# A change to a kernel

A Trainium2 kernel in Tile. Each change is traced through the code before it is run; then its result is given, and at the end why.

## The inputs

From the reference program:

~~~python
D_MODEL = 1024
BATCH = 1
SEQ = 512
DEPTH = 1
DEC_BATCH = 1
DEC_SEQ = 512
PAST_LEN = 128
N_HEADS = 16
N_KV_HEADS = 4
HEAD_DIM = 64
Q_PER_KV = N_HEADS // N_KV_HEADS
WINDOW = 128
BLOCK = 128
N_BUCKETS = 32
MAX_DISTANCE = 128
ATTN_Q = N_HEADS * HEAD_DIM
ATTN_KV = N_KV_HEADS * HEAD_DIM
NEG_INF = -1e30
SSM_WIDTH = D_MODEL
SSM_GROUP = 16
SSM_GROUPS = SSM_WIDTH // SSM_GROUP
SSM_STATE = 64
N_DIR = 2
DT_MIN = 0.001
DT_MAX = 0.1
D_FF = 4 * D_MODEL
EPS = 1e-6
IN_SPLITS = (ATTN_Q, ATTN_Q + ATTN_KV, ATTN_Q + 2 * ATTN_KV,
             ATTN_Q + 2 * ATTN_KV + SSM_WIDTH,
             ATTN_Q + 2 * ATTN_KV + SSM_WIDTH + D_MODEL)
IN_COLS = ATTN_Q + 2 * ATTN_KV + SSM_WIDTH + 2 * D_MODEL
kernel_name = "hybrid_s5_window_gqa_encoder"
_drawn_inputs = setup_inputs
def setup_inputs(seed: int = 0) -> dict:
    key = jax.random.key(seed)
    ks = jax.random.split(key, 24)
    nrm = jax.random.normal
    f32 = jnp.float32
    G, P, C = SSM_GROUPS, SSM_STATE, SSM_GROUP
    lam_im_base = jnp.broadcast_to(jnp.pi * jnp.arange(P, dtype=f32), (DEPTH, N_DIR, G, P))
    return {
        "x_prompt": nrm(ks[0], (BATCH, SEQ, D_MODEL), f32),
        "x_sample": nrm(ks[1], (DEC_BATCH, DEC_SEQ, D_MODEL), f32),
        "rel_table": 0.2 * nrm(ks[2], (N_BUCKETS, N_HEADS), f32),
        "ln1": 1.0 + 0.02 * nrm(ks[3], (DEPTH, D_MODEL), f32),
        "w_in": nrm(ks[4], (DEPTH, D_MODEL, IN_COLS), f32) * D_MODEL ** -0.5,
        "q_gain": 1.0 + 0.02 * nrm(ks[5], (DEPTH, HEAD_DIM), f32),
        "k_gain": 1.0 + 0.02 * nrm(ks[6], (DEPTH, HEAD_DIM), f32),
        "sink": 0.5 * nrm(ks[7], (DEPTH, N_HEADS), f32),
        "lam_re": -0.5 + 0.01 * nrm(ks[8], (DEPTH, N_DIR, G, P), f32),
        "lam_im": lam_im_base + 0.01 * nrm(ks[9], (DEPTH, N_DIR, G, P), f32),
        "log_dt": jax.random.uniform(ks[10], (DEPTH, N_DIR, G), f32,
                                     math.log(DT_MIN), math.log(DT_MAX)),
        "b_re": nrm(ks[11], (DEPTH, N_DIR, G, P, C), f32) * (2.0 * C) ** -0.5,
        "b_im": nrm(ks[12], (DEPTH, N_DIR, G, P, C), f32) * (2.0 * C) ** -0.5,
        "c_re": nrm(ks[13], (DEPTH, N_DIR, G, C, P), f32) * (2.0 * P) ** -0.5,
        "c_im": nrm(ks[14], (DEPTH, N_DIR, G, C, P), f32) * (2.0 * P) ** -0.5,
        "d_skip": nrm(ks[15], (DEPTH, SSM_WIDTH), f32),
        "w_glu": nrm(ks[16], (DEPTH, D_MODEL, D_MODEL), f32) * D_MODEL ** -0.5,
        "b_glu": 0.01 * nrm(ks[17], (DEPTH, D_MODEL), f32),
        "w_out": nrm(ks[18], (DEPTH, D_MODEL, D_MODEL), f32) * D_MODEL ** -0.5,
        "ln2": 1.0 + 0.02 * nrm(ks[19], (DEPTH, D_MODEL), f32),
        "w_up": nrm(ks[20], (DEPTH, D_MODEL, D_FF), f32) * D_MODEL ** -0.5,
        "w_down": nrm(ks[21], (DEPTH, D_FF, D_MODEL), f32) * D_FF ** -0.5,
    }
def setup_inputs(seed=0):
    import zlib
    import numpy as np
    out = dict(_drawn_inputs(seed))
    spreads = {}
    factors = {'rel_table': 4.861,
     'ln1': 8.0,
     'q_gain': 8.0,
     'k_gain': 8.0,
     'sink': 8.0,
     'lam_re': 64.0,
     'lam_im': 19.862,
     'log_dt': 160.856,
     'b_re': 38.84,
     'b_im': 39.208,
     'c_re': 37.603,
     'c_im': 39.056,
     'b_glu': 64.0,
     'ln2': 8.66}
    for name, (base, spread) in spreads.items():
        noise = np.random.default_rng([zlib.crc32(name.encode()), seed]).standard_normal(out[name].shape)
        drawn = base * np.exp(spread * noise) if base else spread * noise
        out[name] = __import__('jax').numpy.asarray(drawn.astype(out[name].dtype))
    for name, factor in factors.items():
        out[name] = (out[name] * factor).astype(out[name].dtype)
    return out
~~~

## The kernel

This version passes the check below. Parts that the changes do not touch are left out, as marked.

~~~python
import math
from contextlib import ExitStack
import numpy as np
import concourse.bass as bass
import concourse.tile as tile
from concourse import mybir
from concourse.masks import make_identity
from concourse._compat import with_exitstack
F32 = mybir.dt.float32
F32R = mybir.dt.float32r
I32 = mybir.dt.int32
AF = mybir.ActivationFunctionType
ALU = mybir.AluOpType
AX = mybir.AxisListType
P = 128
D = 1024
SEQ = 512
NTOK = 1024
NT = NTOK // P
KT = D // P
NSEQ = 2
HALF = 512
CB = 256
N_HEADS = 16
N_KV = 4
G = 4
HD = 64
BLOCK = 128
NB = SEQ // BLOCK
# ... lines 30 to 36 left out
T = 8
NCHUNK = SEQ // T
# ... lines 39 to 47 left out
U_BLK, GA_BLK, GS_BLK = 0, 8, 16
# ... lines 49 to 55 left out
def hybrid_layer(ctx, tc, x, xT, rel, onehot, early, w_qkv, w_ug, q_gain, k_gain, sink,
                 b_re, b_im, c_re, c_im, d_skip, w_glu, b_glu, w_out, ln2, w_up, w_down, out):
    nc = tc.nc
    V, S, PE, GP, SP = nc.vector, nc.scalar, nc.tensor, nc.gpsimd, nc.sync
# ... lines 60 to 62 left out
    dram = ctx.enter_context(tc.tile_pool(name="dram", bufs=1, space=DRAM))
# ... lines 64 to 81 left out
    ga_scr = dram.tile([KT, P, NTOK], F32, name="ga_scr")
    gs_scr = dram.tile([KT, P, NTOK], F32, name="gs_scr")
    mix_scr = dram.tile([KT, P, NTOK], F32, name="mix_scr")
    x1_scr = dram.tile([NTOK, D], F32, name="x1_scr")
    a_scr = dram.tile([7, P, NPAIR, HALF], F32, name="a_scr")
    rs_scr = dram.tile([NSEQ, N_HEADS, HALF], F32, name="rs_scr")
# ... lines 88 to 101 left out
    class Gate:
# ... lines 103 to 113 left out
        def multiply(self, n):
            for i in range(self.k, min(self.k + n, 6 * KT)):
                s, (k, p) = i // (3 * KT), divmod(i % (3 * KT), 3)
                if i % (3 * KT) == 0:
                    self.ps[s] = acc()
                PE.matmul(self.ps[s], self.w[p == 2][:, k, :], hT[s][p == 1][:, k, :],
                          start=i % (3 * KT) == 0, stop=i % (3 * KT) == 3 * KT - 1)
            self.k += n
        def evacuate(self, s):
            if s == 0:
                self.sg = evp.tile([P, NTOK], F32, tag="ev", name="sg")
# ... lines 125 to 148 left out
    evp_cm = tc.tile_pool(name="evp", bufs=2)
    evp = evp_cm.__enter__()
# ... lines 151 to 177 left out
    def column_in(n):
        src = w_ug[U_BLK + n] if n < KT else w_ug[GA_BLK + n - KT]
# ... lines 180 to 189 left out
        for fn in owed[:n]:
            fn()
        del owed[:n]
    def u_steps(c):
# ... lines 194 to 198 left out
        def step(s, k):
            if s + k == 0:
                up.append(evp.tile([P, T, NSEQ, NCHUNK], F32, tag="ev", name="up"))
# ... lines 202 to 209 left out
    def gate_steps(n):
        gate = gates[n]
# ... lines 212 to 226 left out
    with tc.tile_pool(name="xin", bufs=2, reuse_waits="tile") as xin, tc.tile_pool(name="ssmc", bufs=1) as sc:
# ... lines 228 to 236 left out
        rows, columns, first_w = {}, {}, []
# ... lines 238 to 241 left out
        def x_columns(s, k0=0, k1=KT):
            for k in range(k0, k1):
                columns[s, k] = xin.tile([P, HALF], F32, tag="xc", name="xc", bufs=8)
                SP.dma_start(columns[s, k], xT[k, :, s * HALF:(s + 1) * HALF])
        for c in range(2):
            first_w.append((xin.tile([P, KT, P], F32, tag="uw_raw", name="uw_raw"),
# ... lines 248 to 270 left out
        def exp_exact(dst, src):
# ... lines 272 to 276 left out
            V.scalar_tensor_tensor(r, n, -LN2_LO, r, op0=ALU.mult, op1=ALU.add)
            V.tensor_scalar(q, r, 1.0 / 5040.0, 1.0 / 720.0, op0=ALU.mult, op1=ALU.add)
            V.tensor_mul(q, q, r)
            for cf in (1.0 / 120.0, 1.0 / 24.0, 1.0 / 6.0, 0.5, 1.0):
                V.scalar_tensor_tensor(q, q, cf, r, op0=ALU.add, op1=ALU.mult)
            V.tensor_scalar_add(q, q, 1.0)
            bits = sc.tile([P, GROUPS], I32, tag="ex_i", name="ex_i")
            V.tensor_scalar(bits, n, 127.0, 8388608.0, op0=ALU.add, op1=ALU.mult)
# ... lines 285 to 293 left out
        def row_root(t):
# ... lines 295 to 298 left out
            GP.tensor_scalar_add(ss, ss, EPS)
            GP.tensor_tensor(root[t], ss, neg_half[:, 0:1], op=ALU.pow)
        def scaled(s, k):
            xn = xin.tile([P, HALF], F32, tag="rn_xn", name="rn_xn", bufs=3)
            hi, lo = [q[:, k, :] for q in hT[s]]
            V.scalar_tensor_tensor(xn, columns[s, k], ln1_sb[:, k:k + 1], spread_ps[s], op0=ALU.mult, op1=ALU.mult)
            S.copy(hi, xn)
            if k % 2:
                return lambda: GP.tensor_tensor(lo, xn, hi.bitcast(F32), op=ALU.subtract)
# ... lines 308 to 326 left out
        w_los.append(dve_owed.pop())
        u_w = [w for raw, w in first_w] + [weights[2]]
        out_ps = {}
        ups = [xin.tile([P, T, NSEQ, NCHUNK], F32, tag="up", name="up", bufs=3) for c in range(3)]
        def u_out(c, s):
            S.copy(ups[c][:, :, s, :], out_ps[c, s].rearrange("p (k t) -> p t k", t=T))
        def angles():
            yield lambda: V.tensor_mul(ang, li, dt)
            yield lambda: V.tensor_scalar(kk, ang, 1.0 / (2.0 * math.pi), ROUND_MAGIC, op0=ALU.mult, op1=ALU.add)
            yield lambda: V.tensor_scalar_add(kk, kk, -ROUND_MAGIC)
            for part in (TWO_PI_1, TWO_PI_2, TWO_PI_3):
                yield lambda: V.scalar_tensor_tensor(ang, kk, -part, ang, op0=ALU.mult, op1=ALU.add)
# ... lines 339 to 344 left out
        def first_power():
# ... lines 346 to 348 left out
            V.tensor_scalar(sh, sh, -2.0, 1.0, op0=ALU.mult, op1=ALU.add)
            V.tensor_mul(pr[:, 1, :], mag, sh)
            V.tensor_mul(pi[:, 1, :], mag, sn)
        for s in range(NSEQ):
            for c in range(3):
                out_ps[c, s] = (tps, tps, sps, sps, acc, lambda: ps_o.tile([P, 512], F32, tag="po", name="po"))[s * 3 + c]()
            for k in range(KT):
                if k + 1 < KT:
                    owed.append(scaled(s, k + 1))
                elif s == 0:
                    owed.append(scaled(1, 0))
# ... lines 360 to 365 left out
                if s == 0 and k < 2:
                    w_los.append(weight_half(*first_w[k], 1))
                if s == 0 and k == 2:
                    second.pop(0)()
                    w_los.append(dve_owed.pop())
# ... lines 371 to 387 left out
                if s == 1 and k in (2, 5):
                    pay(cast_owed, 1)
                    w_los.append(dve_owed.pop())
                order = [(p, c) for p in (0, 2, 1) for c in range(3)]
                if s + k == 0:
                    order.append(order.pop(5))
# ... lines 394 to 396 left out
        for fn in w_los:
            fn()
# ... lines 399 to 418 left out
        for pl, src in ((1, pr), (0, pi)):
            sv = src.rearrange("p n (q g) -> p n q g", g=SG)
# ... lines 421 to 443 left out
        S.copy(a8s[:, 0], pr[:, 8, None, :, None].to_broadcast([P, 2, GROUPS, NSEQ]))
        for ri in range(2):
            S.activation(a8s[:, 1, ri], pi[:, 8, :, None].to_broadcast([P, GROUPS, NSEQ]), AF.Copy, scale=(1.0, -1.0)[ri])
        pay(act_owed)
        pay(dve_owed)
        ev, bv = [q.rearrange("p n q r g -> p (n q) r g") for q in (e2, b2)]
        V.tensor_sub(e_s.rearrange("p n (q g) -> p (n q) g", g=SG), ev[:, :, 1], ev[:, :, 0])
# ... lines 451 to 453 left out
    if True:
        h = hp.tile([P, NCHUNK, 2, GROUPS, NSEQ], F32, name="h")
        GP.memset(h[:, 0], 0.0)
        with tc.tile_pool(name="ssmt", bufs=2) as sp:
            coefs, made, u_in, turned, lag_ks = {}, {}, {}, {}, {}
            def coefficients(c):
# ... lines 460 to 468 left out
                for dst, src in ((bk, bb), (ck, cx)):
                    re, im = [src[:, i].rearrange("p (q g) c -> p q (g c)", g=SG) for i in range(2)]
                    d0, d1 = [dst[:, :, i].rearrange("p q g c -> p q (g c)") for i in range(2)]
                    if src is bb:
                        V.scalar_tensor_tensor(d0, re, -1.0, im, op0=ALU.mult, op1=ALU.subtract)
                        V.tensor_sub(d1, im, re)
                    else:
                        V.tensor_sub(d0, re, im)
                        V.scalar_tensor_tensor(d1, re, -1.0, im, op0=ALU.mult, op1=ALU.subtract)
# ... lines 478 to 498 left out
            def tables(q):
# ... lines 500 to 504 left out
                made[q] = bpre, ctab
            def table_out(q):
                SP.dma_start(ct_scr[:, q].rearrange("p r g n -> p (r g n)"), made[q][1].rearrange("p r g n c -> p (r g n c)"))
            def inputs_in(q, gp):
                u_sb = u_in[q, gp] = sp.tile([P, SH, NSEQ * NCHUNK], F32, tag="u_sb", name="u_sb")
                g0 = q * SG + gp * SH
                SP.dma_start(u_sb, u_scr[g0 // 8][:, :, g0 % 8:g0 % 8 + SH].rearrange("t c g k -> (t c) g k"))
            def turn(q, gp):
                bm = turned[gp] = sp.tile([P, 2, SH, P], F32, tag="bm", name="bm")
                ps = tps()
                for i in range(4):
                    PE.transpose(ps[:, i * P:(i + 1) * P],
                                 made[q][0][:, i // SH, gp * SH + i % SH].rearrange("p t c -> p (t c)"), ident)
# ... lines 518 to 529 left out
            def lags(q):
                ks = lag_ks[q] = sp.tile([48, SG, 9, CH], F32, tag="ks", name="ks", bufs=1)
                ctab = made[q][1]
# ... lines 533 to 543 left out
                GP.tensor_tensor(dg[32:48], dd[32:48, g0:g0 + SG, None].to_broadcast([16, SG, CH]),
                                 ident[32:48, None, 32:48].to_broadcast([16, SG, CH]), op=ALU.mult)
                GP.tensor_tensor(ks[32:48, :, 8, :], ks[32:48, :, 8, :], dg[32:48], op=ALU.add)
# ... lines 547 to 598 left out
        for t in range(T):
            GP.dma_start(toep_scr[t], lag_scr[:, :, 7 - t:15 - t, :].rearrange("c g l n -> c g (l n)"))
        ssmb_cm.__exit__(None, None, None)
        coef_cm.__exit__(None, None, None)
    def head_rms(ps, pool):
        psv = ps.rearrange("p (h d) -> p h d", h=G)
        sq = pool.tile([P, G, HD], F32, tag="sq", name="sq", bufs=1)
        S.activation(sq, psv, AF.Square, scale=HD ** -0.5)
        def power():
            ms = small.tile([P, G], F32, tag="ms", name="ms")
            V.reduce_sum(ms, sq, axis=AX.X)
            rq = small.tile([P, G], F32, tag="rq", name="rq")
            GP.tensor_scalar_add(ms, ms, EPS)
            GP.tensor_tensor(rq, ms, neg_half[:, 0:G], op=ALU.pow)
            return psv, rq
        return power
    class Block:
        def __init__(self, src, homes, pool_low=False):
            self.pool_low, self.src, self.homes, self.w, self.raws = pool_low, src, homes, [], {}
        def load(self, i):
            self.raws[i] = cpool.tile([P, 2, CB], F32, tag="c_raw", name="w_raw")
            SP.dma_start(self.raws[i], self.src[:, i * 2:i * 2 + 2, :])
        def piece(self, i):
            if i % 2 == 0:
                pool, tags = self.homes[i // 2]
                self.w.append([pool.tile([P, KT // 2, CB], F32R, tag=tag, name=name) for tag, name in zip(tags, ("w_hi", "w_lo"))])
# ... lines 625 to 630 left out
            if self.pool_low:
                return lambda: GP.tensor_tensor(lo[:, sl, :], raw, hi[:, sl, :].bitcast(F32), op=ALU.subtract)
            return lambda: V.tensor_sub(lo[:, sl, :], raw, hi[:, sl, :].bitcast(F32))
        def multiply(self, ps, act, col, i0, i1):
            for i in range(i0, min(i1, 3 * KT)):
                k, p = divmod(i, 3)
                PE.matmul(ps, act[p == 2][:, k, col:col + P], self.w[k // 4][p == 1][:, k % 4, :],
                          start=i == 0, stop=i == 3 * KT - 1)
    w_g, g_ps = {}, {}
    def column_parts(m, at_once=True):
# ... lines 641 to 652 left out
        for i in range(2):
            load(i)
            subs.append(part(i))
        return w, subs
    class Column:
        def __init__(self, m):
            self.m, self.i, self.ps = m, 0, {}
        def multiply(self, n):
            for i in range(self.i, min(self.i + n, 6 * KT)):
                s, (k, p) = i // (3 * KT), divmod(i % (3 * KT), 3)
                if k + p == 0:
                    self.ps[s] = acc()
                PE.matmul(self.ps[s], w_g[self.m][p == 2][:, k, :], y_part(s, int(p == 1), k),
                          start=k + p == 0, stop=k == KT - 1 and p == 2)
            self.i += n
# ... lines 668 to 676 left out
    kn = knp.tile([P, NT, N_KV, HD], F32, name="kn")
    w_k = Block(w_qkv[K_BLK], [(knp, ("x_hi", "x_lo")), column])
    w_v = Block(w_qkv[V_BLK], [column, (evp, ("ev", "ev"))])
    with tc.tile_pool(name="ssmo", bufs=2, reuse_waits="tile") as sp:
        def bias_in():
            rel_sb = sp.tile([N_BUCKETS + 1, N_HEADS], F32, tag="st", name="rel_sb", bufs=3)
            GP.memset(rel_sb, NEG_INF)
# ... lines 684 to 687 left out
        def bias_out(rel_sb, oh_sb):
            ps = tps()
            PE.matmul(ps[0:N_HEADS, :], rel_sb, oh_sb, start=True, stop=True)
            ln_sb = sp.tile([N_HEADS, LINE], F32, tag="st", name="ln_sb", bufs=3)
            S.copy(ln_sb, ps[0:N_HEADS, :])
            GP.dma_start(line_one, ln_sb)
            GP.dma_start(line_scr, line_one[:, None, :].to_broadcast([N_HEADS, P, LINE]))
        def scan_step(i):
            tt = sp.tile([P, 2, 2, GROUPS, NSEQ], F32, tag="ysb", name="tt")
            V.tensor_mul(tt.rearrange("p d r g s -> p d (r g s)"),
                         h[:, i].rearrange("p r g s -> p (r g s)")[:, None].to_broadcast([P, 2, 2 * GROUPS * NSEQ]),
# ... lines 699 to 729 left out
        def tables_in(q):
            g0 = q * SH
            u_sb = sp.tile([P, SH, NSEQ * NCHUNK], F32, tag="u_sb", name="u_sb", bufs=5)
# ... lines 733 to 738 left out
        def turn_states(q):
            g0 = q * SH
            st = states[q] = sp.tile([P, 2, SH, NSEQ, NCHUNK], F32, tag="st", name="st", bufs=3)
# ... lines 742 to 759 left out
        def gelu(q):
            if q % 2 == 0:
                outs["y"] = sp.tile([P, SI, NSEQ * NCHUNK], F32, tag="ysb", name="ysb")
# ... lines 763 to 770 left out
        for n, gate in enumerate(late):
            for s in range(NSEQ):
                for i in range(3):
                    work.append((lambda gate=gate: gate.multiply(8),
                                 (lambda gate=gate, s=s: gate.evacuate(s)) if i == 2 else None))
        key_rows, owed_k = [], []
        def key_mm(t, i0, i1):
            if i0 == 0:
                key_rows.append(acc()[:, 0:CB])
            w_k.multiply(key_rows[t], hT[t // 4], t % 4 * P, i0, i1)
        def key_end(t):
# ... lines 782 to 785 left out
            owed_k.append(scale)
        for t in range(NT):
            for i in range(2):
                work.append((lambda t=t, i=i: key_mm(t, i * 12, i * 12 + 12),
# ... lines 790 to 798 left out
        with ordered:
            V.tensor_scalar_mul(gain_q, gain_q, HD ** -0.5)
            V.tensor_scalar_mul(nsink, nsink, -1.0)
            done = 0
            for q in range(NQ):
# ... lines 804 to 810 left out
                for fn in ready:
                    nxt = fn()
                    if callable(nxt):
                        owed_k.append(nxt)
                until = (q + 1) * len(work) // NQ
                for mm, end in work[done:until]:
# ... lines 817 to 819 left out
                done = until
# ... lines 821 to 823 left out
            while owed_k:
                ready, owed_k[:] = owed_k[:], []
                for fn in ready:
                    nxt = fn()
                    if callable(nxt):
                        owed_k.append(nxt)
# ... lines 830 to 833 left out
    va = vap.tile([P, NT, N_KV, P], F32R, name="va")
    w_q0 = Block(w_qkv[Q_BLK], [(knp, ("x_hi", "x_lo")), column])
    wyp_cm = tc.tile_pool(name="wyp", bufs=1, reuse_waits="tile")
    wyp = wyp_cm.__enter__()
    with tc.tile_pool(name="att", bufs=2, reuse_waits="tile") as ap:
        steps = [(j, sq) for j in range(N_KV) for sq in range(NSEQ)]
        weights, keys, queries, biases = {0: w_q0}, {}, {}, {}
        def weight_pieces(j):
            weights[j] = Block(w_qkv[Q_BLK + j], [(wyp, ("y_hi", "y_lo")) if j % 2 else (knp, ("x_hi", "x_lo")), column], True)
            return [(lambda i=i: weights[j].load(i), lambda i=i: weights[j].piece(i)) for i in range(4)]
        def load_biases(j, h=None):
            biases.setdefault(j, [])
            for h in (range(G) if h is None else (h,)):
                bias = ap.tile([P, 3 * BLOCK], F32, tag="bias", name="bias", bufs=5)
                SP.dma_start(bias, bass.AP(line_scr.tensor, line_scr.offset + (j * G + h) * P * LINE + BLOCK - 1,
                                           [[LINE - 1, P], [1, 3 * BLOCK]]))
                biases[j].append(bias)
        def key_copies(j, sq):
            kd = ap.tile([P, 4, 2, HD], F32, tag="qn", name="kd")
            GP.tensor_copy(kd, kn[:, sq * 4:sq * 4 + 4, j, None, :].to_broadcast([P, 4, 2, HD]))
            return kd
        def key_turn(j, sq, kd):
            kh = ap.tile([P, HALF], F32R, tag="kh", name="kh")
            kl = ap.tile([P, HALF], F32R, tag="kl", name="kl")
            keys[j, sq] = (kh, kl)
# ... lines 859 to 861 left out
            queries[j, sq] = ap.tile([P, G, HALF], F32R, tag="qa", name="qa")
            return (lambda: S.activation(kh, ps, AF.Copy, scale=gain_k),
                    lambda: V.scalar_tensor_tensor(kl, ps, gain_k, kh.bitcast(F32), op0=ALU.mult, op1=ALU.subtract))
        class Tile:
            def __init__(self, j, sq, t):
                self.key, self.t, self.k, self.qn = (j, sq), t, 0, None
                self.ps = acc()[:, 0:CB]
            def project(self, n):
                (j, sq), col = self.key, self.t * P
                weights[j].multiply(self.ps, hT[sq], col, self.k, self.k + n)
                self.k += n
            def square(self):
                self.psv = self.ps.rearrange("p (h d) -> p h d", h=G)
                self.sq = ap.tile([P, G, HD], F32, tag="sq", name="sq", bufs=1)
                S.activation(self.sq, self.psv, AF.Square, scale=HD ** -0.5)
            def power(self):
                ms = small.tile([P, G], F32, tag="ms", name="ms")
                V.reduce_sum(ms, self.sq, axis=AX.X)
                self.rq = small.tile([P, G], F32, tag="rq", name="rq")
                GP.tensor_scalar_add(ms, ms, EPS)
                GP.tensor_tensor(self.rq, ms, neg_half[:, 0:G], op=ALU.pow)
# ... lines 883 to 896 left out
            def high(self):
                for src, gain, hi, lo in self.sides():
                    S.activation(hi, src, AF.Copy, scale=gain)
            def low(self):
                for src, gain, hi, lo in self.sides():
                    V.scalar_tensor_tensor(lo, src, gain, hi.bitcast(F32), op0=ALU.mult, op1=ALU.subtract)
        class Unit:
            def __init__(self, j, sq, qb, sums, ya):
                self.j, self.sq, self.qb, self.sums, self.ya = j, sq, qb, sums, ya
                self.k0, self.k1 = max(qb - 1, 0), min(qb + 2, NB)
# ... lines 907 to 909 left out
                GP.tensor_copy(self.p[:, :, 0], nsink[:, j * G:(j + 1) * G])
                self.nmx = small.tile([P, G], F32, tag="nmx", name="nmx")
                self.s, self.pt, self.hl = {}, {}, {}
            def scores(self, h):
                ps = self.s[h] = sps()
                qs = queries[self.j, self.sq][:, h, self.qb * P:(self.qb + 1) * P]
                for i, kk in enumerate(keys[self.j, self.sq]):
                    PE.matmul(ps[:, 0:self.nk], qs, kk[:, self.k0 * P:self.k1 * P], start=i == 0, stop=i == 1)
            def largest(self, h):
                hh, b0 = self.j * G + h, (self.k0 - self.qb + 1) * P
# ... lines 920 to 922 left out
            def exp(self, h):
                p = self.p[:, h, 0:1 + self.nk]
                S.activation(p, p, AF.Exp, bias=self.nmx[:, h:h + 1], scale=-1.0,
                             accum_out=self.sums[:, h, self.qb:self.qb + 1])
# ... lines 927 to 934 left out
            def low(self, i):
                pl = ap.tile([P, 512], F32R, tag="pl", name="pl")
                V.tensor_sub(pl, self.pt[i], self.hl[i][0].bitcast(F32))
                self.hl[i].append(pl)
            def value(self, i, part):
                if i == 0 and part == 0:
                    self.po = ps_o.tile([P, 512], F32, tag="po", name="po")
                vv = va[:, self.sq * 4 + self.k0 + i, self.j, :]
# ... lines 943 to 946 left out
            def add(self):
                pov = self.po[0:64].rearrange("p (m e t) -> p m e t", m=2, e=2)
                olv = self.ol.rearrange("p (m e) t -> p m e t", m=2)
                for e in range(2):
                    V.tensor_add(self.ya[e * 64:(e + 1) * 64, :, self.qb * P:(self.qb + 1) * P], pov[:, :, e], olv[:, :, e])
        class Divide:
            def __init__(self, j, sq, sums, ya, last=False):
                self.j, self.sq, self.sums, self.ya, self.last = j, sq, sums, ya, last
                self.queue = GP if last else SP
            def invert(self):
                self.rs = small.tile([P, G * NB], F32, tag="rsum", name="rsum", bufs=2)
                V.reciprocal(self.rs, self.sums.rearrange("p h b -> p (h b)"))
            def turn(self):
                j, sq = self.j, self.sq
                pt = tps()
                PE.transpose(pt[0:G * NB, 0:P], self.rs, ident)
# ... lines 963 to 979 stand in the diff
            psv = ps.rearrange("p (h d) -> p h d", h=N_KV)
            S.copy(va[:, t, :, 0:HD], psv)
            V.tensor_sub(va[:, t, :, HD:P], psv, va[:, t, :, 0:HD].bitcast(F32))
        def entry():
# ... lines 984 to 1011 left out
        def y_in(m, home):
            yr = home if isinstance(home, bass.AP) else home[0].tile([P, T, NSEQ, NCHUNK], F32, tag=home[1], name="yr")
# ... lines 1014 to 1017 left out
        def y_low(m, s):
            lo, hi = [y_part(s, i, m).rearrange("p (t k) -> p t k", t=T) for i in (1, 0)]
            GP.tensor_tensor(lo, y_rows[m][:, :, s, :], hi.bitcast(F32), op=ALU.subtract)
        def first_column(k, seqs=range(NSEQ)):
# ... lines 1022 to 1027 left out
        def pieces_of(i):
            if i == 0:
                return weight_pieces(1)
            if i == len(steps) - 2:
                w_g[0], subs = column_parts(0, False)
                return subs
            if i % 2 == 1:
                pending[:] = weight_pieces(i // 2 + 2) if i // 2 + 2 < N_KV else []
# ... lines 1036 to 1039 left out
        y_rows, made = [], None
# ... lines 1041 to 1043 left out
        ap.tile([P, 2, HALF], F32, tag="ya", name="ya")
        loads_in_order = tc.manual_schedule(engines={mybir.EngineType.SP})
        loads_in_order.__enter__()
        if True:
            rows = entry()
            for i, (j, sq) in enumerate(steps):
                nxt = steps[i + 1] if i + 1 < len(steps) else None
                sums = small.tile([P, G, NB], F32, tag="sm", name="sm", bufs=2)
                ya = ap.tile([P, 2, HALF], F32, tag="ya", name="ya")
                extra = pieces_of(i)
                last = i == len(steps) - 1
                if i == len(steps) - 2:
                    y_tiles = [[[t_[:, 0:4, :], t_[:, 4:8, :]] for t_ in slot(slot_a)]]
                if i == len(steps) - 1:
                    y_rows += [y_in(2 + n, home) for n, home in enumerate(((wyp, "y_hi"), (wyp, "y_lo"), (cpool, "c_hi"), (cpool, "c_lo")))]
                    pair = ap.tile([P, 2, T, NSEQ, NCHUNK], F32, tag="qa", name="yr_pair")
                    y_rows += [y_in(6 + n, pair[:, n]) for n in range(2)]
                for qb in range(NB):
                    if extra:
                        extra[0][0]()
                    t = {(0, 1): 0, (0, 2): 1, (0, 3): 2, (1, 2): 3, (1, 3): 4, (2, 2): 5, (2, 3): 6, (3, 3): 7}.get((i, qb))
                    if t is not None:
                        SP.dma_start(y2_scr[:, :, t, :].rearrange("g c k -> c g k"), y_scr[t])
                    if i == len(steps) - 2 and qb == 1:
# ... lines 1068 to 1074 stand in the diff
                    new_biases = (lambda h: load_biases(nxt[0], h)) if nxt and qb == NB - 1 and sq == 1 else nop
                    new_biases(0)
                    cur.scores(0)
                    cur.largest(0)
                    new_biases(1)
# ... lines 1080 to 1082 left out
                    if last and qb:
                        y_high(2 * qb, 1, V.tensor_copy)
# ... lines 1085 to 1088 left out
                    if last and qb == 1:
# ... lines 1090 to 1092 left out
                    if last and qb:
                        for s in range(NSEQ):
                            y_low(2 * qb, s)
# ... lines 1096 to 1098 left out
                    if last and not qb:
# ... lines 1100 to 1104 left out
                    if last:
                        if qb == 0:
                            first_column(0, (0,))
                            first_column(1, (0,))
                        elif qb == 1:
                            first_column(1, (1,))
                        else:
                            first_column(2 * qb - 1)
# ... lines 1113 to 1116 left out
                    if last and not qb:
                        turned.low()
                        turned = None
                    if qb == 0 and nxt:
                        kd = key_copies(*nxt)
# ... lines 1122 to 1129 stand in the diff
                    cur.scores(2)
                    cur.largest(2)
                    new_biases(3)
                    if n3:
                        prev.turn(1)
# ... lines 1135 to 1139 left out
                    if last:
                        y_high(2 * qb + 1, 0 if qb else 1, S.copy)
# ... lines 1142 to 1150 left out
                    if last:
                        y_low(2 * qb + 1, 0 if qb else 1)
# ... lines 1153 to 1159 left out
                    if div:
                        div.turn()
# ... lines 1162 to 1166 left out
                    cur.exp(3)
                    key_high()
                    if n3 > 2:
                        prev.low(2)
# ... lines 1171 to 1179 stand in the diff
                    if rows and not sooner:
                        rows.high()
                    turned = rows
                    project(4)
                    if last:
                        first_column(2 * qb, range(NSEQ) if qb else (1,))
# ... lines 1186 to 1192 left out
                        new.square()
                    if n3:
                        prev.lower_part()
                    if last and qb < NB - 1:
# ... lines 1197 to 1203 stand in the diff
                    hpool_cm.__exit__(None, None, None)
                    slot_b = opers.enter_context(tc.tile_pool(name="slot_b", bufs=1, side="right", reuse_waits="tile"))
                    y_tiles.append(split_slot())
            loads_in_order.__exit__(None, None, None)
# ... lines 1208 to 1215 stand in the diff
            prev.turn(0)
            prev.high(0)
            first_column(KT - 1, (0,))
            prev.low(0)
# ... lines 1220 to 1230 left out
            gl0 = ap.tile([P, NSEQ, T, NCHUNK], F32, tag="p", name="gl0", bufs=3)
            for s in range(NSEQ):
                S.activation(gl0[:, s].rearrange("p t k -> p (t k)"), g_ps[s], AF.Sigmoid, bias=bglu_sb[:, 0:1])
            S.activation(gs0, gs0, AF.Sigmoid)
            ahead.multiply(6)
# ... lines 1236 to 1242 stand in the diff
            w_g[2], subs_g = column_parts(2)
# ... lines 1244 to 1250 stand in the diff
                V.tensor_add(z0, z0, gl0[:, s])
    for cm in (wyp_cm, vap_cm, knp_cm):
        cm.__exit__(None, None, None)
    slot_c, slot_d = [opers.enter_context(tc.tile_pool(name=f"slot_{n}", bufs=1, side="right", reuse_waits="tile")) for n in "cd"]
# ... lines 1255 to 1259 left out
    def load_piece(n):
# ... lines 1261 to 1265 left out
        raws.append((n, raw))
    def split_piece():
        n, raw = raws.pop(0)
        if n == 4:
            w4.append([slot_b.tile([P, 4, HALF], F32R, tag=f"b{i}", name=f"w{i}_1") for i in range(2)])
# ... lines 1271 to 1274 left out
    def put(dst, src, cs, at_once=True):
        S.copy(dst[0][:, :, cs], src)
        sub = lambda: V.tensor_sub(dst[1][:, :, cs], src, dst[0][:, :, cs].bitcast(F32))
        return sub() if at_once else sub
    class Rows:
# ... lines 1280 to 1299 left out
        def square(self, b):
# ... lines 1301 to 1303 left out
            if b:
                self.rs = small.tile([P, 1], F32, tag="rs", name="rs")
                GP.tensor_scalar_add(self.rs, self.ss[:, 0:1], EPS)
                GP.tensor_tensor(self.rs, self.rs, self.ss[:, 1:2], op=ALU.add)
                GP.tensor_tensor(self.rs, self.rs, neg_half[:, 0:1], op=ALU.pow)
                S.dma_start(x1_scr[self.row:self.row + P, :], self.x)
        def norm(self):
            self.xn = rn2.tile([P, D], F32, tag="xn", name="rn_xn")
            V.scalar_tensor_tensor(self.xn, self.x, self.rs, ln2_bc, op0=ALU.mult, op1=ALU.mult)
        def turn(self):
            self.xb = []
            for kq in range(2):
# ... lines 1316 to 1319 left out
                self.xb.append(ps.rearrange("p (k t) -> p k t", k=4))
        def first_rows(self):
            for dst, src in zip((B11, B21), self.xb):
                put(dst, src, self.cs)
# ... lines 1324 to 1345 left out
            self.t3 = put(T3, self.t1, cs, False)
        def sums_b(self):
            self.t3()
        def sums_c(self, at_once=True):
            V.tensor_sub(self.t2, self.t2, self.s21)
# ... lines 1351 to 1358 stand in the diff
            SP.dma_start(gs_.rearrange("p t s k -> p (t s k)"), gs_scr[m])
            yr = gpool.tile([P, T, NSEQ, NCHUNK], F32, tag="yr", name="yr", bufs=1)
            SP.dma_start(yr.rearrange("p t s k -> p (t s k)"), y2_scr[m * 8:(m + 1) * 8].rearrange("g c t k -> (g c) (t k)"))
            return gs_, yr, ga, at
# ... lines 1363 to 1369 stand in the diff
            gl = gpool.tile([P, T, NCHUNK], F32, tag="gl", name="gl")
            S.activation(gl.rearrange("p t k -> p (t k)"), ps, AF.Sigmoid, bias=bglu_sb[:, m:m + 1])
            return gl
        def mix(m, s, gl):
            gs_, at = gated[m][0], gated[m][3]
            z = gpool.tile([P, HALF], F32, tag="z", name="z")
            V.tensor_mul(z.rearrange("p (k t) -> p t k", t=T), gl, gs_[:, :, s, :])
            zs = at[:, s * HALF:(s + 1) * HALF]
            V.tensor_add(zs, z, zs)
# ... lines 1379 to 1385 stand in the diff
                z0 = at0[:, s * HALF:(s + 1) * HALF]
                S.copy(hi, z0)
                V.tensor_sub(lo, z0, hi.bitcast(F32))
            return nop
        late = first_evac
        for m in range(1, KT):
            col = ahead if m == 1 else Column(m)
            for s in range(NSEQ):
                col.multiply(max((s + 1) * 3 * KT - col.i, 0))
# ... lines 1395 to 1406 left out
                for sub in subs:
                    sub()
                gate = m if m < 3 and s == 0 else m + 1 if s and 2 <= m < KT - 1 else 0
                if gate:
# ... lines 1411 to 1416 stand in the diff
                    load_piece(m - 2)
                    if m == KT - 2:
                        load_piece(m - 1)
                late = lambda m=m, s=s, gl=gl: mix(m, s, gl)
# ... lines 1421 to 1439 left out
    def first_parts(src, home):
        hi, lo = home
        S.copy(hi, src)
        return lambda: V.tensor_sub(lo, src, hi.bitcast(F32))
    with tc.tile_pool(name="wout", bufs=1, reuse_waits="tile") as wb:
# ... lines 1445 to 1492 left out
        for t in range(1, 4):
            old = rows1[t - 1]
            rows1.append(Rows(1, t))
# ... lines 1496 to 1531 left out
    def put_a(n, r, src):
        S.dma_start(a_scr[n - 1, :, r, :], src)
# ... lines 1534 to 1550 left out
    def parts(src, at_once=True):
        hi = up1.tile([P, 4, P], F32R, tag="u_hi", name="u_hi", bufs=4)
        lo = up1.tile([P, 4, P], F32R, tag="u_lo", name="u_lo", bufs=4)
        S.copy(hi, src)
        sub = lambda: V.tensor_sub(lo, src, hi.bitcast(F32))
# ... lines 1556 to 1559 left out
    begun, made = {}, {}
    last = rows1[3]
# ... lines 1562 to 1570 left out
    last.norm()
# ... lines 1572 to 1576 left out
    last.turn()
    made[2], made2 = parts(sm[1], False)
    last.old_rows(0)
    x12, x22 = last.xb
    cs = last.cs
    tt0, tt1 = last.temp("tt0"), last.temp("tt1")
    V.tensor_sub(tt0, x12, last.s11)
# ... lines 1584 to 1590 left out
    x22c = last.temp("x22")
    S.copy(x22c, x22)
    V.tensor_sub(sm[2], a11_, a21_)
    V.tensor_sub(last.s11, x22c, x12)
    made[3], made3 = parts(sm[2], False)
    t3 = put(T3, last.s11, cs, False)
# ... lines 1597 to 1599 left out
    made[1], made1 = parts(sm[0], False)
# ... lines 1601 to 1605 left out
    last.old_rows(1)
    b22()
    V.tensor_sub(tt1, tt1, last.s21)
    t4_put = put(T4, tt1, cs, False)
    V.tensor_sub(sm[3], a12_, sm[1])
    made[4], made4 = parts(sm[3], False)
# ... lines 1612 to 1636 left out
    with tc.tile_pool(name="up", bufs=2, reuse_waits="tile") as fp:
        def raw_parts(src):
            hi = fp.tile([P, 4, P], F32R, tag="f_hi", name="f_hi", bufs=3)
            lo = fp.tile([P, 4, P], F32R, tag="f_lo", name="f_lo", bufs=3)
            first_parts(src, (hi, lo))()
# ... lines 1642 to 1672 left out
        for r in range(NPAIR):
# ... lines 1674 to 1682 left out
            else:
                w1, w2, w3, w4_ = [lambda p=(following if r else made)[i]: p for i in range(1, 5)]
# ... lines 1685 to 1720 left out
    with tc.tile_pool(name="down0", bufs=2, side="right", reuse_waits="tile") as d0, \
# ... lines 1722 to 1727 left out
        def product_d(n, aside=()):
            aside = list(aside)
            ps = entry_ps if n == 1 else [bank() for _ in range(4)]
            for r in range(0, NPAIR, 2):
# ... lines 1732 to 1744 left out
                for src, tag in ((a, "a"), (b, "b")):
                    hi = (d0 if tag == "a" else dp).tile([P, 2, HALF], F32R, tag=tag + "_hi", name=tag + "_hi")
                    lo = dp.tile([P, 2, HALF], F32R, tag=tag + "_lo", name=tag + "_lo")
                    S.copy(hi, src)
                    V.tensor_sub(lo, src, hi.bitcast(F32))
                    hl.append((hi, lo))
# ... lines 1751 to 1754 left out
        def residual(sq, c):
            xq = dp.tile([P, 4, HALF], F32, tag="xq", name="xq", bufs=1)
            SP.dma_start(xq, x1_scr[sq * HALF:(sq + 1) * HALF, c * HALF:(c + 1) * HALF].rearrange("(t p) n -> p t n", p=P))
            return xq
        def store(src, t, sq, c):
            row = sq * HALF + t * P
            SP.dma_start(out[row:row + P, c * HALF:(c + 1) * HALF], src)
        def added(dst, src, xq):
            return [lambda t=t: V.tensor_add(dst[:, t], src[:, t], xq[:, t]) for t in range(4)]
# ... lines 1764 to 1779 left out
        for t in range(4):
            V.tensor_add(q4[:, t], ps[t], q4[:, t])
            store(q4[:, t], t, 0, 1)
        xq = residual(1, 0)
        ps = product_d(7)
        for t in range(4):
            V.tensor_add(q1[:, t], ps[t], q1[:, t])
            V.tensor_add(q5[:, t], q5[:, t], q1[:, t])
            store(q5[:, t], t, 1, 1)
        ps = product_d(2, added(q1, q1, xq))
        for t in range(4):
            V.tensor_add(q3[:, t], ps[t], q3[:, t])
            store(q3[:, t], t, 0, 0)
        ps = product_d(4)
        for t in range(4):
            V.tensor_sub(q1[:, t], q1[:, t], ps[t])
            store(q1[:, t], t, 1, 0)
# ... lines 1797 to 1811 left out
def layout(inputs):
# ... lines 1813 to 1819 left out
    arrays = {
        "x": x,
        "xT": x.T.reshape(KT, P, NTOK),
# ... lines 1823 to 1845 left out
def kernel(**inputs):
# ... lines 1847 to 1850 left out
    for name, a in layout(inputs).items():
        arrays[f"in_{name}_dram"] = a
        args.append(nc.dram_tensor(f"in_{name}_dram", a.shape, mybir.dt.from_np(a.dtype), kind="ExternalInput").ap())
    out = nc.dram_tensor("out_0_dram", (NTOK, D), F32, kind="ExternalOutput").ap()
# ... lines 1855 to 1859 left out
~~~

## The check

Each version is built for the chip and then run in the instruction-level simulator with its race detector on. The run must end, and the outputs must be finite and agree with the reference within bounds. A version can fail by a data race, a semaphore race, a deadlock, NaN or inf, wrong values, a read of memory that it has not written, or a refusal by the build. The simulator fills memory that was never written with NaN and refuses most reads of bytes that still belong to an earlier tile. Tile gives a tile its slot at its first write; tiles of one tag take their slots in the order in which the code first writes them, while other ready work may be reordered; a deadlock over slots is found when the kernel is built.

## Change 1, to the kernel above

~~~diff
--- before.py
+++ after.py
@@ -963,17 +963,24 @@
                 row = wyp.tile([G * NB, P], F32, tag="row", name="row", bufs=1)
                 S.copy(row, pt[0:G * NB, 0:P])
                 self.queue.dma_start(rs_scr[sq, j * G:(j + 1) * G, :].rearrange("h (b t) -> (h b) t", b=NB), row)
-                self.fac = (ap.tile([P, 2, HALF], F32, tag="ya", name="fac") if self.last
-                            else evp.tile([P, 2, HALF], F32, tag="ev", name="fac"))
+                if j == N_KV - 1:
+                    return
+                self.fac = evp.tile([P, 2, HALF], F32, tag="ev", name="fac")
                 for e in range(2):
                     src = rs_scr[sq, j * G + e, :]
-                    self.queue.dma_start(self.fac[e * 64:(e + 1) * 64],
-                                         bass.AP(rs_scr.tensor, src.offset, [[0, 64], [2 * HALF, 2], [1, HALF]]))
+                    SP.dma_start(self.fac[e * 64:(e + 1) * 64],
+                                 bass.AP(rs_scr.tensor, src.offset, [[0, 64], [2 * HALF, 2], [1, HALF]]))
+            def columns(self, scr):
+                return scr[2 * self.j:2 * self.j + 2, :, self.sq * HALF:(self.sq + 1) * HALF].rearrange("m p t -> p m t")
+            def gate_load(self):
+                self.ga = evp.tile([P, 2, HALF], F32, tag="ev", name="ga")
+                SP.dma_start(self.ga, self.columns(ga_scr))
+            def gate(self):
+                GP.tensor_tensor(self.ya, self.ya, self.ga, op=ALU.mult)
             def multiply(self):
-                j, sq = self.j, self.sq
                 GP.tensor_tensor(self.ya, self.ya, self.fac, op=ALU.mult)
-                self.queue.dma_start(mix_scr[2 * j:2 * j + 2, :, sq * HALF:(sq + 1) * HALF].rearrange("m p t -> p m t"),
-                                     self.ya)
+            def store(self):
+                self.queue.dma_start(self.columns(mix_scr), self.ya)
         def values(t):
             ps = acc()[:, 0:CB]
             w_v.multiply(ps, hT[t // 4], t % 4 * P, 0, 3 * KT)
@@ -1068,7 +1075,13 @@
                         y_rows += [y_in(m, (knp, tag)) for m, tag in enumerate(("x_hi", "x_lo"))]
                     cur = Unit(j, sq, qb, sums, ya)
                     n3 = prev.nkb if prev else 0
-                    div = Divide(*steps[i - 1], *done) if qb == 1 and i > 0 else None
+                    if qb == 0 and i > 0:
+                        made = Divide(*steps[i - 1], *done)
+                        if not last:
+                            made.gate_load()
+                    div = made if qb == 1 else None
+                    if last and div:
+                        div.store()
                     new = Tile(*nxt, qb) if nxt else None
                     project = new.project if new else nop
                     kd = None
@@ -1122,8 +1135,11 @@
                     if i == len(steps) - 2 and qb >= 2:
                         y_high(qb - 2, 0, GP.tensor_copy)
                         y_low(qb - 2, 0)
+                    if div and not last:
+                        div.gate()
                     if made and qb == NB - 1 and not last:
                         made.multiply()
+                        made.store()
                         made = None
                     if div:
                         div.invert()
@@ -1171,9 +1187,6 @@
                     if last and qb:
                         y_high(2 * qb + 1, 1, V.tensor_copy)
                         y_low(2 * qb + 1, 1)
-                    if made and last and qb == NB - 1:
-                        made.multiply()
-                        made = None
                     if turned:
                         turned.low()
                     key_low()
@@ -1197,7 +1210,6 @@
                         y_high(2 * qb + 2, 0, S.copy)
                     if extra:
                         lower = extra.pop(0)[1]()
-                    made = div or made
                     owed, prev, rows = prev, cur, new
                 done = sums, ya
                 if i == len(steps) - 2:
@@ -1208,8 +1220,6 @@
             ahead = Column(1)
             gs0 = wyp.tile([P, T, NSEQ, NCHUNK], F32, tag="y_lo", name="gs")
             SP.dma_start(gs0.rearrange("p t s k -> p (t s k)"), gs_scr[0])
-            ga0 = wyp.tile([P, NTOK], F32, tag="y_hi", name="ga")
-            SP.dma_start(ga0, ga_scr[0])
             at0 = evp.tile([P, NTOK], F32, tag="ev", name="at")
             SP.dma_start(at0, mix_scr[0])
             owed.add()
@@ -1236,7 +1246,6 @@
             prev.add()
             div = Divide(*steps[-1], *done, True)
             div.invert()
-            V.tensor_mul(at0, at0, ga0)
             ahead.multiply(6)
             div.turn()
             V.tensor_mul(gs0, gs0, y_rows[0])
@@ -1244,7 +1253,7 @@
             for sub in subs_g:
                 sub()
             ahead.multiply(18)
-            div.multiply()
+            div.store()
             for s in range(NSEQ):
                 V.tensor_mul(gl0[:, s], gl0[:, s], gs0[:, :, s, :])
                 z0 = at0[:, s * HALF:(s + 1) * HALF].rearrange("p (k t) -> p t k", t=T)
@@ -1351,8 +1360,10 @@
             return put(T4, self.t2, self.cs, at_once)
     with tc.tile_pool(name="glu", bufs=2, reuse_waits="tile") as gpool:
         def loads(m):
-            ga = gpool.tile([P, NTOK], F32, tag="ga", name="ga", bufs=1)
-            SP.dma_start(ga, ga_scr[m])
+            ga = None
+            if m >= 2 * N_KV - 2:
+                ga = gpool.tile([P, NTOK], F32, tag="ga", name="ga", bufs=1)
+                SP.dma_start(ga, ga_scr[m])
             at = gpool.tile([P, NTOK], F32, tag="at", name="at", bufs=3)
             SP.dma_start(at, mix_scr[m])
             gs_ = evp.tile([P, T, NSEQ, NCHUNK], F32, tag="ev", name="gs")
@@ -1363,7 +1374,14 @@
         def gate_in(m, low):
             gs_, yr, ga, at = gated[m]
             S.activation(gs_, gs_, AF.Sigmoid)
-            V.tensor_mul(at, at, ga)
+            if ga is not None:
+                V.tensor_mul(at, at, ga)
+                fac = gpool.tile([P, NTOK], F32, tag="ga", name="fac", bufs=1)
+                for e in range(2):
+                    src = rs_scr[0, 2 * m + e, :]
+                    SP.dma_start(fac[e * 64:(e + 1) * 64].rearrange("p (s t) -> p s t", s=NSEQ),
+                                 bass.AP(rs_scr.tensor, src.offset, [[0, 64], [N_HEADS * HALF, NSEQ], [1, HALF]]))
+                owed_fac.append(lambda: V.tensor_mul(at, at, fac))
             low()
             V.tensor_mul(gs_, gs_, yr)
         def bank_out(m, ps):
@@ -1379,7 +1397,7 @@
             hi, lo = [q[:, m, :] for q in mixT[s]]
             S.copy(hi, zs)
             return lambda: V.tensor_sub(lo, zs, hi.bitcast(F32))
-        gated = {1: loads(1)}
+        gated, owed_fac = {1: loads(1)}, []
         def first_evac():
             for s in range(NSEQ):
                 hi, lo = [q[:, 0, :] for q in mixT[s]]
@@ -1411,6 +1429,9 @@
                     gate_in(gate, low)
                 else:
                     low()
+                    for fn in owed_fac:
+                        fn()
+                    owed_fac.clear()
                 if s == 0 and m < KT - 1:
                     gated[m + 1] = loads(m + 1)
                 if s and 2 <= m < KT - 1:
~~~

### Trace

**1. Hunks in order.**
- `Divide.turn`: returns before `fac` when `j == N_KV - 1`. Otherwise `fac` is always in `evp` tag "ev" and loaded on SP.
- New `columns`, `gate_load` (`ga` in tag "ev", from `ga_scr`) and `gate` (GP multiply of `ya` by `ga`). `multiply` is split from `store` (`ya` to `mix_scr`).
- Loop head: `Divide` is made at `qb == 0`; `gate_load` runs if not last; `div = made` at `qb == 1`; on the last step `div.store()` runs at once.
- Loop middle: `div.gate()` at qb 1; `multiply` and `store` at qb 3, not last.
- The last-step multiply is removed, and so is `made = div or made`.
- Tail: `ga0` and its multiply are removed; `div.multiply()` becomes `div.store()`.
- `loads`: `ga` only for m of 6 and 7.
- `gate_in`: for those m, multiply by `ga`, load `fac` from `rs_scr`, and queue the multiply in `owed_fac`.
- `owed_fac` is created, and drained in the `else` branch.

**2. Which Divide takes which path.** `steps` has 8 entries, (0,0), (0,1) … (3,0), (3,1). At i=1 the Divide is for (0,0), and at i=6 for (2,1); neither has j of 3, so both get `ga`, `fac`, `multiply` and `store`. At i=7 it is for (3,0): `last` is true, so no `gate_load`, and `turn` returns early. The tail Divide is for (3,1). The split between early and late scaling is therefore consistent: m = 0..5 are complete in `mix_scr`, while m = 6, 7 await gate and factor.

**3. Factor rows for m = 6, 7.** Is `rs_scr[0, 2 * m + e, :]` the right head? In `turn`, heads are `j * G + e` plus a step of `2 * HALF` for the second column block. Block 2j+b thus uses head 4j+2b+e, which is 2m+e. For m=7, e=1 that is head 15. The sequence step `N_HEADS * HALF` is the sequence stride of `rs_scr` [2, 16, 512]. The indices agree.

**4. `owed_fac` order and the one "ga" slot.** At m=5, s=0, `loads(6)` writes `ga`. At m=5, s=1, gate = 6: `at` is multiplied by `ga`, and `fac` is written to the same slot afterwards. At m=6, s=0, gate = 0, so the `else` branch drains `fac`, and only then does `loads(7)` write `ga`. At m=6, s=1, gate = 7; at m=7, s=0 the drain runs. `late` for m=6 is set after its drain, and `mix(7, 0)` after m=7's. `at` for m=0 comes from `mix_scr[0]`, already complete by step 2. No slot cycle appears here.

**5. Slots of "ev", bufs 2.** At i=1 qb 0, `ga` is written; its last reader is `gate` at qb 1. `fac` is written in `turn` at qb 1 and read at qb 3. At i=2, `ga` takes the slot of the first `ga`, already read. At i=6, `ga` and `fac` follow the same alternation, and `at0` then follows. The first `ga` also needs the second half of `w_v` to be released, since that half is homed in `(evp, ("ev", "ev"))`. When the last `values(t)` runs is in left-out lines; nothing can be set down about it. The printed lines show no cycle.

**6. Operands.** `gate` is a GpSimd multiply with all operands in SBUF, and `mix_scr`/`ga_scr` are both [KT, P, NTOK], so `columns` gives [128, 2, 512] on both. This is legal.

**7. When is `ya` complete?** `Unit.add` writes `self.ya[e * 64:(e + 1) * 64, :, self.qb * P:(self.qb + 1) * P]`, one 128-column quarter per unit. Question: is every quarter written before each new reader of `ya`?

The rotation at the end of an iteration is `owed, prev, rows = prev, cur, new`. After the loop, `prev` is unit (7, qb 3) and `owed` is unit (7, qb 2). The tail then calls `owed.add()` and, further down, `prev.add()`. So a unit is not added in the iteration in which it is `prev`; its add comes when it is `owed`. The position of `if n3: prev.lower_part()`, near the end of an iteration with only `y_high`, `extra` and the rotation after it, fits this.

**8. The last step by hand.** Iteration (7, 0): `owed` is unit (6, 2), `prev` is unit (6, 3), and the Divide is made with `done = sums, ya` of step 6. Quarter 2 is added in this iteration. The rotation makes `owed` unit (6, 3).

Iteration (7, 1): the printed lines from `for qb in range(NB)` include, in order, the `extra` load, the `y2_scr` copy for t, `cur = Unit(...)`, `div = made if qb == 1 else None`, then `if last and div: div.store()`. No `owed.add()` stands among them, and the lines down to `new_biases(1)` are all printed. The add of unit (6, 3) can come only in lines after that.

So `self.queue.dma_start(self.columns(mix_scr), self.ya)`, on SP because this Divide has `last=False`, is traced while columns 384..511 of both blocks of `ya` have no writer. The dependency recorded is on the adds of quarters 0, 1 and 2 only; the later add of quarter 3 is a write after this read and is made to wait for it. No wait can make the store see the missing quarter.

**9. What those bytes hold.** The unwritten `ap.tile(... tag="ya", name="ya")` before the loop takes no slot. Tag "ya" in `ap` has 2 buffers, so step 6 reuses the slot of step 4. Its last quarter still belongs to step 4's tile. The DMA reads the whole [128, 2, 512] tile, so it reaches 256 of 1024 elements per partition not written by this tile. The simulator refuses such a read. Were it allowed, tokens 384..511 of sequence 0 in blocks 6 and 7 would also be wrong.

**10. The other readers of `ya`.** `div.gate()` at qb 1 for i=1..6 stands well down the iteration, past left-out lines where `owed.add()` may run; it cannot be placed from the printed text. `made.multiply()` at qb 3 is two iterations later, safe. The tail `div.store()` comes after `prev.add()`, so all four quarters are written.

**11. Weighing.** Indices, the "ga" slot and the late factor hold. The early `div.store()` of the last step reads a quarter of `ya` that its tile has not written, on every schedule, since the read precedes the write in traced order. The forecast is a refused read during the attention phase; wrong values would only be its later consequence.

Verdict before the run: it reads memory that it has not written, or goes out of bounds (chance of passing: 5 in 100).

### Result

The version read memory that it had not written, or went out of bounds.

~~~text
RuntimeError: Attempt to read data for sbuf tensor ya_7277 (id: 1103) accessed memory that's potentially conflicting with
  - ya_6429 (line 1059, id: 979)
~~~

## Trying a fix

Steps 8 and 9 found this fault. The refused tile `ya_7277` (id 1103) overlaps the older `ya_6429` (id 979, line 1059), as they describe. The message names no step, so tying `ya_7277` to step 6 is likely. The repair must trace `store` after unit (6, 3) is added.

~~~diff
--- before.py
+++ after.py
@@ -1081,6 +1081,6 @@
                             made.gate_load()
                     div = made if qb == 1 else None
-                    if last and div:
-                        div.store()
+                    if last and qb == 2:
+                        made.store()
                     new = Tile(*nxt, qb) if nxt else None
                     project = new.project if new else nop
~~~

Unit (6, 3) is `owed` only during iteration (7, 1), and the rotation then drops it, so its add precedes the head of iteration (7, 2). `made` still holds that Divide, since only the branch for `not last` clears it. The SP queue gains no slot, only a later store. The main risk is `div.gate()` at `qb == 1`: if the left-out add follows it, the same refusal returns. Its late place makes that less likely. Chance of passing: 80 in 100.

The patched version passed the check.

The run confirms that the patch cures the fault: at the head of iteration (7, 2) all four quarters are written. The call that adds unit (6, 3) is in left-out lines, so the try inferred its place from the rotation, and the pass bears that out. The patch moves only the store of the last step, which ties the refused read to that store and `ya_7277` to step 6. It passed in the simulator and was not run on a chip. The rest of the change stands. `div.gate()`, the forecast's main risk, needed no mending for this check; no run tested it alone.

## Why change 1 failed

The rule comes from the message: a DMA's read, like most reads, may not touch bytes that still belong to an earlier tile. A store of a whole tile, such as this one, must therefore be traced after every part of the tile has been written. The old kernel was protected because its only store sat inside `multiply`, which ran at `qb == NB - 1` or, for the last Divide, in the tail after `prev.add()`.

A chip would be harmed too (not run): by the code, stale values reach `mix_scr`, and the later add only waits for that read.

The trace in hindsight. The forecast was right. Step 8 decided it, by listing the printed lines ahead of the store and finding no add of unit (6, 3); step 9 gave the slot's earlier owner. Step 7's claim that a unit "is not added in the iteration in which it is `prev`" was inferred from the tail and the rotation, because the call itself is in left-out lines; the message fits it. Step 10 left `div.gate()` unplaced. The patched version leaves that call where it was and passes, which is evidence that the add comes before it. Step 5's doubt about the release of `w_v` is closed for this check: the patched version builds with the same "ev" allocations.

To carry over. When a change moves a read of a whole tile, such as a store, earlier in a software-pipelined loop, follow the rotation of unit names to the iteration and line where the last unwritten part of the tile is filled, and check that the read comes after it.
